# A change to a kernel

A Trainium2 kernel in raw Bass. Each change is traced through the code before it is run; then its result is given, and at the end why.

## The inputs

From the reference program:

~~~python
D_MODEL = 1024
BATCH = 1
SEQ = 512
DEPTH = 2
DEC_BATCH = 8
DEC_SEQ = 1
PAST_LEN = 512
PAGE_SIZE = 128
N_A_LAYERS = DEPTH // 2
N_B_LAYERS = DEPTH - N_A_LAYERS
SSM_EXPAND = 2
SSM_WIDTH = SSM_EXPAND * D_MODEL
SSM_GROUP = 16
SSM_GROUPS = SSM_WIDTH // SSM_GROUP
SSM_STATE = 64
SSM_CHUNK = 128
DT_MIN = 0.001
DT_MAX = 0.1
HEAD_DIM = 64
N_HEADS = D_MODEL // HEAD_DIM
ATTN_WIDTH = N_HEADS * HEAD_DIM
DILATION_GROUPS = ((128, 1), (512, 4), (2048, 16))
N_GROUPS = len(DILATION_GROUPS)
MAX_WINDOW = max(w for w, _ in DILATION_GROUPS)
ALIBI_MAX_EXP = 8.0
RMS_EPS = 1e-6
NEG_INF = -1e30
kernel_name = 'yoco_s5_dilated_alibi_step'
~~~

The reference program's inputs, by name, type and shape:

~~~text
x_prompt: float32 [1, 512, 1024]
x_sample: float32 [8, 1, 1024]
state_s5_re: float32 [1, 8, 128, 64]
state_s5_im: float32 [1, 8, 128, 64]
cache_kv: float32 [8, 512, 2, 16, 64]
a_norm_pre: float32 [1, 1024]
a_w_in: float32 [1, 1024, 4096]
a_lam_re: float32 [1, 128, 64]
a_lam_im: float32 [1, 128, 64]
a_log_dt: float32 [1, 128]
a_b_re: float32 [1, 128, 64, 16]
a_b_im: float32 [1, 128, 64, 16]
a_c_re: float32 [1, 128, 16, 64]
a_c_im: float32 [1, 128, 16, 64]
a_d: float32 [1, 2048]
a_w_glu: float32 [1, 2048, 4096]
a_b_glu: float32 [1, 4096]
a_w_out: float32 [1, 2048, 1024]
a_norm_post: float32 [1, 1024]
kv_norm: float32 [1024]
w_kv: float32 [1024, 2048]
b_norm_pre: float32 [1, 1024]
b_w_in: float32 [1, 1024, 4096]
b_w_out: float32 [1, 1024, 1024]
b_norm_post: float32 [1, 1024]
~~~

## The kernel

This version passes the check below. Parts that the changes do not touch are left out, as marked.

~~~python
import math
from contextlib import ExitStack
import concourse.bass as bass
from concourse import mybir
F32 = mybir.dt.float32
F32R = mybir.dt.float32r
ALU = mybir.AluOpType
ACT = mybir.ActivationFunctionType
AX_X = mybir.AxisListType.X
P = 128
D = 1024
DT = D // P
W2 = 2048
WT = W2 // P
SEQ = 512
NS = 8
TOK = SEQ + NS
CUTS = ((0, 256), (256, TOK))
G = 128
NP = G // 2
CH = 16
ST = 64
L = 8
NC = SEQ // L
EPS = 1e-6
C_FIRST = NC + 1
C_LAST = C_FIRST + NS
# ... lines 28 to 40 left out
    def at(self, name, shape, offset, dtype=F32):
        size = 4
        for n in shape[1:]:
            size *= n
        size = (size + 31) // 32 * 32
        assert self.base + offset + size <= self.end, (name, offset, size, self.end - self.base)
        return self.nc.alloc_sbuf_tensor_at(name, shape, dtype, offset=self.base + offset), offset + size
class Dense:
    def __init__(self, nc, mem, name, units, first):
        def sem(x):
            return nc.alloc_semaphore(f"{name}_{x}")
        self.nc = nc
        self.mem = mem
# ... lines 54 to 57 left out
        self.lo_ready = sem("lo_ready")
        self.unit_read = sem("unit_read")
        self.acc_free = [sem("acc_free0"), sem("acc_free1")]
    def load(self, sp, n, s, block):
        sp.wait_ge(self.lo_ready, n + 1)
        sp.dma_start(self.mem.raw[s][:, :, :], block).then_inc(self.landed[s], 16)
    def split_hi(self, act, n, s, turn):
        act.wait_ge(self.landed[s], 16 * (turn + 1))
        act.wait_ge(self.unit_read, n + 1)
        act.activation(self.mem.wh[s][:, :, :], self.mem.raw[s][:, :, :], ACT.Copy).then_inc(self.hi_ready, 1)
    def split_lo(self, pool, n, s):
        pool.wait_ge(self.hi_ready, n + 1)
        pool.tensor_tensor(self.mem.wl[s][:, :, :], self.mem.raw[s][:, :, :],
                           self.mem.wh[s][:, :, :].bitcast(F32), ALU.subtract).then_inc(self.lo_ready, 1)
    def start(self, pe):
        pe.sem_inc(self.unit_read, 2)
        for a in range(2):
            pe.sem_inc(self.acc_free[a], 1)
    def load_first(self, sp, before=None, total=0):
        for n in range(2):
            if before:
                sp.wait_ge(before.lo_ready, total + n + 1)
# ... lines 80 to 83 left out
    def split_hi_first(self, act, before=None, total=0):
        for n in range(2):
# ... lines 86 to 88 left out
            act.activation(self.mem.wh[n][:, :, :], self.mem.raw[n][:, :, :], ACT.Copy).then_inc(self.hi_ready, 1)
    def split_lo_first(self, pool):
        pool.sem_inc(self.lo_ready, 2)
# ... lines 92 to 95 left out
    def multiply(self, pe, n, s, a, xh, xl, k0, first, last):
        pe.wait_ge(self.lo_ready, n + 3)
        self.products(a, s, xh, xl, k0, first, last)
    def products(self, a, s, xh, xl, k0, first, last, wait_block=None):
        nc, mem = self.nc, self.mem
# ... lines 101 to 110 left out
    def first_tiles(self, pe, xh, xl, wait_block):
        nc, mem = self.nc, self.mem
        for a in range(2):
            pe.wait_ge(self.acc_free[a], 1)
        pe.wait_ge(self.lo_ready, 4)
# ... lines 116 to 124 left out
    def early_tile(self, pe, xh, xl, wait_block):
        for u in range(2):
            pe.wait_ge(self.lo_ready, u + 3)
# ... lines 128 to 139 left out
def paired(eng, start, end, body):
    if start % 2:
        body(start, 1, start // 2)
        start += 1
    if end - start >= 4:
        with eng.Fori(start // 2, end // 2) as h:
            body(2 * h, 0, h)
            body(2 * h + 1, 1, h)
    else:
        for i in range(start, end // 2 * 2):
            body(i, i % 2, i // 2)
    if end % 2:
        body(end - 1, 0, end // 2)
def plan(nc):
    mem = Memory(nc)
    o = 0
    mem.ident, o = mem.at("ident", [P, P], o)
    mem.ones, o = mem.at("ones", [P, P], o)
    mem.vec, o = mem.at("vec", [P, NVEC], o)
    mem.cst, o = mem.at("cst", [P, 8], o)
    o = 2048
    mem.xT, o = mem.at("xT", [P, DT, TOK], o)
    mem.acth_at = o
    mem.acth, o = mem.at("act_hi", [P, WT, TOK], o, F32R)
    mem.actl_at = o
    mem.actl, o = mem.at("act_lo", [P, WT, TOK], o, F32R)
    mem.ring_at = o
    mem.raw, mem.wh, mem.wl = [], [], []
# ... lines 168 to 175 left out
    mem.rest = o
    return mem
class Norm:
    def __init__(self, nc, mem, name, at):
        def sem(x):
            return nc.alloc_semaphore(f"{name}_{x}")
        self.nc, self.mem, self.name = nc, mem, name
        self.sq = []
# ... lines 184 to 190 left out
        self.root, at = mem.at(f"{name}_root", [P, TOK], at)
        self.rstd, at = mem.at(f"{name}_rstd", [P, TOK], at)
# ... lines 193 to 196 left out
    def start(self, pe):
        pe.sem_inc(self.summed, 2)
    def square(self, act, f, q, x):
        act.wait_ge(self.summed, f + 1)
        act.activation(self.sq[q][:, :], x, ACT.Square).then_inc(self.squared, 1)
    def add(self, pe, f, q, first=False, last=False):
        pe.wait_ge(self.squared, f + 1)
        for h, (lo, hi) in enumerate(CUTS):
# ... lines 205 to 209 left out
        for h, (lo, hi) in enumerate(CUTS):
# ... lines 211 to 217 left out
    def apply(self, v, gains, first, n0=0):
        mem = self.mem
        def low(f):
            v.wait_ge(self.act_hi, n0 + f + 1)
            v.tensor_tensor(mem.actl[:, first + f, :], self.tmp[f % 2][:, :],
                            mem.acth[:, first + f, :].bitcast(F32), ALU.subtract).then_inc(self.act_lo, 1)
# ... lines 224 to 232 left out
    def apply_tile(self, v, gains, first, f, n0):
        mem = self.mem
# ... lines 235 to 237 left out
        v.tensor_tensor(mem.actl[:, first + f, :], self.tmp[f % 2][:, :],
                        mem.acth[:, first + f, :].bitcast(F32), ALU.subtract).then_inc(self.act_lo, 1)
        v.wait_ge(self.act_lo, n0 + f + 1)
    def apply_tile_hi(self, act, first, f, n0):
        act.wait_ge(self.scaled, n0 + f + 1)
        act.activation(self.mem.acth[:, first + f, :], self.tmp[f % 2][:, :], ACT.Copy).then_inc(self.act_hi, 1)
    def apply_hi(self, act, first, n0=0):
        for f in range(DT):
            act.wait_ge(self.scaled, n0 + f + 1)
            act.activation(self.mem.acth[:, first + f, :], self.tmp[f % 2][:, :], ACT.Copy).then_inc(self.act_hi, 1)
NB = 8
BG = G // NB
BP = BG // 2
def couple(mem, v, a8, b, src, dst, terms, total, chain, n):
    x, y = (mem.XH[:, :, cols(b, BP), i:i + NC - 1:2] for i in (src, dst))
    for z in range(2):
        a = a8[:, z, :, cols(b, BP)].unsqueeze(3).broadcast_to([P, 2, BP, NC // 2])
        ins = v.tensor_tensor(terms[:, z, :, :, :], x, a, ALU.mult)
    ins.then_inc(chain, 1)
    v.wait_ge(chain, 3 * n + 1)
    v.tensor_tensor(total[:, :, :, :], terms[:, :, 0, :, :], terms[:, :, 1, :, :], ALU.add).then_inc(chain, 1)
    v.wait_ge(chain, 3 * n + 2)
    v.tensor_tensor(y, y, total[:, :, :, :], ALU.add).then_inc(chain, 1)
    v.wait_ge(chain, 3 * n + 3)
def intake(nc, mem, ten, dram):
    R = mem.rest
    mem.XH, o = mem.at("XH", [P, 2, NP, YC], R)
    xh_end = o
# ... lines 266 to 277 stand in the diff
    ust = []
    for s in range(2):
        t, o = mem.at(f"u_out{s}", [P, TOK], o)
        ust.append(t)
    cbd, o = mem.at("c_blockdiag", [P, BP, 2, 2, CH], o)
    skip, o = mem.at("skip_mask", [P, P], o)
    mem.a8, o = mem.at("a8_matrix", [P, 2, 2, NP], o)
    xtok, _ = mem.at("xtok", [P, SEQ // P, D], 2048)
    vrow, a = mem.at("vrow", [NVEC, P], R)
    lam, a = mem.at("lam", [NP, 2, P], a)
    ldt, a = mem.at("ldt", [NP, 2], a)
    dtr, a = mem.at("dtr", [NP, 2], a)
    lrow, a = mem.at("lrow", [NP, 4, P], a)
    ls, a = mem.at("ls", [P, 4, NP], a)
    dw, a = mem.at("disc", [P, 16, NP], a)
    tm, a = mem.at("powtmp", [P, 4, 4, NP], a)
    crow, a = mem.at("c_rows", [P, 2, CH, ST], a)
    xsam, a = mem.at("xsam", [NS, D], a)
    xsq, _ = mem.at("x_squares", [P, D], mem.acth_at)
    diag, a = mem.at("x_scale", [P, SEQ // P, P], a)
    diag_s, a = mem.at("x_scale_sample", [NS, NS], a)
    ssum, a = mem.at("x_sums", [P, 5], a)
    sroot, a = mem.at("x_roots", [P, 5], a)
    srstd, a = mem.at("x_rstd", [P, 5], a)
    xsn, a = mem.at("x_sample_normed", [P, DT, NS], a)
# ... lines 303 to 309 stand in the diff
    t1, a = mem.at("tab_t1", [P, BP, L, CH], a)
    terms, _ = mem.at("pair_terms", [P, 2, 2, BP, NC // 2], a - 4 * BP * L * CH)
    total, _ = mem.at("pair_sum", [P, 2, BP, NC // 2], a)
    t2, a = mem.at("tab_t2", [P, BP, L, CH], a)
    assert a <= mem.actl_at
    tab, a = [], mem.actl_at + DT * TOK * 4
    for s in range(2):
        t, a = mem.at(f"b_tab{s}", [P, BP, 2, P], a)
        tab.append(t)
    assert a <= mem.ring_at
    acc, aux = mem.acc, mem.aux
# ... lines 321 to 323 left out
    dn = Dense(nc, mem, "u_proj", 1, [w[:, :, cols(n)] for n in range(2)])
    mem.z_proj = nxt = Dense(nc, mem, "z_proj", 1, [w[:, :, W2 + P * n:W2 + P * n + P] for n in range(2)])
    with ExitStack() as ctx:
        def sem(x):
            return nc.alloc_semaphore(f"intake_{x}")
        v_in, c_in, h_in, l_in, b_in = (sem(x) for x in ("vec_in", "c_in", "h0_in", "lam_in", "b_in"))
        x_in = [sem(f"x_in{t}") for t in range(5)]
        masks, rows, dve = sem("masks"), sem("rows"), sem("dve_chain")
        dt_ready, l_full, v_full, v_moved = sem("dt_ready"), sem("lam_transposed"), sem("vec_transposed"), sem("vec_moved")
        a_in, a_out = sem("act_ask"), sem("act_done")
        summed, rooted, scale = sem("x_summed"), sem("x_rooted"), sem("x_scale_ready")
        xs_full, xs_scaled, x_full_n = sem("sample_transposed"), sem("sample_scaled"), sem("x_transposed")
        act_hi, act_lo = sem("act_hi"), sem("act_lo")
# ... lines 337 to 343 stand in the diff
        k_full, k_moved, c_mul = sem("k_full"), sem("k_moved"), sem("c_table")
        masked, paired_up = sem("skip_mask"), sem("paired_up")
        x_full, x_free = sem("x_full"), sem("x_free")
        block = ctx.enter_context(nc.Block())
        @block.sync
        def _(sp):
            for ri, name in enumerate(("a_lam_re", "a_lam_im")):
# ... lines 351 to 354 left out
            xp = ten["x_prompt"][0, :, :].rearrange("(c j) d -> j c d", j=L)
# ... lines 356 to 364 left out
            def store_chunks(b, s, turn):
                sp.wait_ge(U_in[s], 160 * turn + 160)
                at = dram["u_chunks"][bass.ds(b, 1), :, :, :].rearrange("b p g n -> (b p) g n")
                sp.dma_start(at, U[s][:, :, NS:UC]).then_inc(chunks_stored[s], 16)
            def store_and_gather(b, s, turn):
# ... lines 370 to 374 left out
                sp.wait_ge(chunks_stored[s], 16 * turn + 16)
                for j in range(L):
                    sp.dma_start(U[s][CH * j:CH * j + CH, :, NS:XC], su_p[j, :, cols(b, BG), :]).then_inc(U_in[s], 16)
                sp.dma_start(U[s][0:CH, :, NS + C_FIRST:UC], su_s[:, cols(b, BG), :]).then_inc(U_in[s], 16)
                sp.dma_start(U[s][P - CH:P, :, 0:NS], su_s[:, cols(b, BG), :]).then_inc(U_in[s], 16)
            sp.sem_inc(u_stored, 32)
            for s in range(2):
                sp.sem_inc(chunks_stored[s], 16)
            load(1)
            for ri, name in enumerate(("state_s5_re", "state_s5_im")):
# ... lines 385 to 391 left out
            paired(sp, 2, NB, batch)
            nxt.load_first(sp, dn, WT)
            store_chunks(NB - 2, 0, NB // 2 - 1)
# ... lines 395 to 402 stand in the diff
            pool.memset(mem.ones[:, :], 1.0)
            pool.memset(ssum[:, :], 1.0)
            pool.memset(mem.cst[:, :], EPS).then_inc(masks, 1)
            pool.wait_ge(masks, 2)
            pool.affine_select(out=mem.ident[:, :], in_=mem.ident[:, :], compare_op=ALU.not_equal, fill=1.0,
# ... lines 408 to 413 left out
            paired(pool, 2, WT, lambda n, q, h: dn.split_lo(pool, n, q))
            nxt.split_lo_first(pool)
        @block.scalar
        def _(act):
# ... lines 418 to 447 left out
            act.activation(mem.acth[:, 0:DT, SEQ:TOK], xsn[:, :, :], ACT.Copy).then_inc(act_hi, 1)
            for f in range(DT):
                high(f)
            def copy_u(m, i, b):
                dn.wait_tile(act, m)
                act.wait_ge(u_stored, 32 * b + 32)
                act.activation(ust[i][:, :], columns(mem.acc[i]), ACT.Copy).then_inc(u_copied, 1)
                act.wait_ge(u_copied, m + 1)
                act.sem_inc(dn.acc_free[i], 1)
            def copy_tab(b, r):
                act.wait_ge(tr_full, 4 * b + r + 1)
                act.activation(tabT[:, 2 * r:2 * r + 2, :, :],
                               aux[r % 2][:, :].rearrange("p (c z m) -> p c z m", c=2, z=2),
                               ACT.Copy).then_inc(tr_free, 1)
            def copy_x(b, r):
# ... lines 463 to 466 left out
                act.activation(mem.Xs[:, :, pair, :].rearrange("p z c n -> p c z n"), x[:, :, :, 0:NS],
                               ACT.Copy).then_inc(x_free, 1)
            def move(b, h):
                for r in range(2 * h, 2 * h + 2):
                    copy_x(b - 1, r)
                for r in range(2 * h, 2 * h + 2):
                    copy_tab(b, r)
            for b in range(2):
                for i in range(2):
                    copy_u(2 * b + i, i, b)
                    dn.split_hi(act, 2 * b + 2 + i, i, b + 1)
            for r in range(4):
                copy_tab(0, r)
# ... lines 480 to 498 stand in the diff
            def link(ins):
                count[0] += 1
                ins.then_inc(dve, 1)
                v.wait_ge(dve, count[0])
            v.wait_ge(dt_ready, 1)
            dtb = dtr[:, :].unsqueeze(2).broadcast_to([NP, 2, ST])
# ... lines 505 to 507 left out
            v.tensor_copy(lrow[:, 2:4, :], lam[:, :, :]).then_inc(rows, 1)
            v.wait_ge(l_full, 1)
            link(v.tensor_copy(ls[:, :, :], aux[2][:, 0:4 * NP].rearrange("p (q c) -> p q c", q=4)))
            v.sem_inc(a_in, 1)
# ... lines 512 to 523 left out
            v.sem_inc(a_in, 1)
# ... lines 525 to 531 left out
            nr, ar, ai, lr, li = dw[:, 8, :], mem.apow[:, 1, 0, :], mem.apow[:, 1, 1, :], ls[:, 2, :], ls[:, 3, :]
# ... lines 533 to 546 left out
            def powers(n):
                ar, ai = mem.apow[:, 1:n + 1, 0, :], mem.apow[:, 1:n + 1, 1, :]
# ... lines 549 to 556 left out
            def coefficients(j):
                ar, ai = mem.apow[:, L - 1 - j, 0, :], mem.apow[:, L - 1 - j, 1, :]
# ... lines 559 to 564 left out
            def low(f):
                v.wait_ge(act_hi, f + 2)
                v.scalar_tensor_tensor(mem.actl[:, f, 0:SEQ], aux[f % 3][:, :], mem.vec[:, V_APRE + f:V_APRE + f + 1],
                                       mem.acth[:, f, 0:SEQ].bitcast(F32), ALU.mult, ALU.subtract).then_inc(act_lo, 1)
# ... lines 569 to 574 left out
            v.tensor_tensor(diag[:, :, :], mem.ident[:, :].unsqueeze(1).broadcast_to([P, 4, P]),
                            srstd[:, 0:4].unsqueeze(2).broadcast_to([P, 4, P]), ALU.mult).then_inc(scale, 1)
            powers(4)
            v.wait_ge(xs_full, 1)
            v.tensor_tensor(xsn[:, :, :], aux[3][:, P:P + DT * NS].rearrange("p (f n) -> p f n", f=DT),
                            mem.vec[:, V_APRE:V_APRE + DT].unsqueeze(2).broadcast_to([P, DT, NS]), ALU.mult).then_inc(xs_scaled, 1)
            v.wait_ge(xs_scaled, 1)
            v.wait_ge(act_hi, 1)
            v.tensor_tensor(mem.actl[:, 0:DT, SEQ:TOK], xsn[:, :, :], mem.acth[:, 0:DT, SEQ:TOK].bitcast(F32),
                            ALU.subtract).then_inc(act_lo, 1)
# ... lines 585 to 590 left out
            def build(b, tab):
# ... lines 592 to 595 left out
                for z in range(2):
# ... lines 597 to 600 left out
                    v.tensor_tensor(tab[:, :, z, :], t1[:, :, :, :].rearrange("p c j i -> p c (j i)"),
                                    t2[:, :, :, :].rearrange("p c j i -> p c (j i)"),
                                    ALU.subtract if z == 0 else ALU.add).then_inc(mul_done, 1)
# ... lines 604 to 610 left out
            v.sem_inc(mul_done, 1)
# ... lines 612 to 618 left out
            v.tensor_reduce(skip[:, P - CH:P], mem.ident[:, :].rearrange("p (g i) -> p i g", i=CH), AX_X,
                            ALU.add).then_inc(masked, 1)
# ... lines 621 to 628 left out
            v.sem_inc(x_free, 2)
# ... lines 630 to 639 left out
            v.sem_inc(tr_free, 2)
# ... lines 641 to 655 left out
                couple(mem, v, mem.a8, b - 1, 1, 2, terms, total, paired_up, b - 1)
            paired(v, 1, NB - 1, batch)
            copy_k(NB - 1)
            v.wait_ge(x_free, 4 * NB - 2)
# ... lines 660 to 665 stand in the diff
            pe.sem_inc(x_full, 8)
            pe.wait_ge(masks, 3)
            pe.wait_ge(rows, 1)
            for q in range(4):
                ins = nc.tensor.transpose(aux[2][:, NP * q:NP * q + NP], lrow[:, q, :], mem.ident[0:NP, 0:NP])
            ins.then_inc(l_full, 1)
            pe.wait_ge(v_in, 16 * 7)
            nc.tensor.transpose(aux[3][:, 0:NVEC], vrow[:, :], mem.ident[0:NVEC, 0:NVEC]).then_inc(v_full, 1)
# ... lines 674 to 695 left out
            flat = brow[:, :, :, :].rearrange("c e p i -> c (e p) i")
# ... lines 697 to 769 left out
            pe.wait_ge(tab_ready, NB)
# ... lines 771 to 777 left out
            pe.wait_ge(dn.acc_free[0], NB + 1)
            nxt.tile(pe, 0, 0, 0, mem.acth, mem.actl)
            first_half(NB, 0, NB // 2 - 1)
            second_half(NB, 0)
def c_table(mem, v, b, t1, t2, out, mul, n):
# ... lines 783 to 786 left out
    for z in range(2):
# ... lines 788 to 792 left out
        if z == 0:
            v.tensor_tensor(out[:, :, 0, :], a, d, ALU.subtract).then_inc(mul, 1)
        else:
            v.scalar_tensor_tensor(out[:, :, 1, :], a, -1.0, d, ALU.mult, ALU.subtract).then_inc(mul, 1)
    v.wait_ge(mul, 6 * n + 7)
def gate_and_scan(nc, mem, ten, dram):
    o = mem.scan_at
    zst = []
    for s in range(2):
        t, o = mem.at(f"z_out{s}", [P, TOK], o)
        zst.append(t)
# ... lines 804 to 823 stand in the diff
            return nc.alloc_semaphore(f"scan_{x}")
# ... lines 825 to 832 stand in the diff
            for s in range(2):
                sp.sem_inc(z_stored[s], 16)
            def store(m, i):
                sp.wait_ge(z_copied, m + 1)
                sp.dma_start(dram["z"][cols(m), :], zst[i][:, :]).then_inc(z_stored[i], 16)
            def tile(m, i, h):
                dn.load(sp, m, i, w[:, :, bass.ds(W2 + m * P, P)])
                store(m - 2, i)
            for i in range(2):
# ... lines 842 to 855 stand in the diff
        @block.scalar
        def _(act):
            def silu(m, i, h):
                dn.wait_tile(act, m)
                act.wait_ge(z_stored[i], 16 * h + 16)
                act.activation(zst[i][:, :], columns(mem.acc[i]), ACT.Silu).then_inc(z_copied, 1)
                act.wait_ge(z_copied, m + 1)
                act.sem_inc(dn.acc_free[i], 1)
# ... lines 864 to 877 stand in the diff
            v.wait_ge(copied, 1)
# ... lines 879 to 886 stand in the diff
                was = mem.XH[:, :, :, 2 * c].unsqueeze(1).broadcast_to([P, 2, 2, NP])
                now = mem.XH[:, :, :, 2 * c + 2]
                v.tensor_tensor(m1[:, :, :, :], was, a16[:, :, :, :], ALU.mult).then_inc(step, 1)
                v.wait_ge(step, 3 * c + 3)
                v.tensor_tensor(m2[:, :, :], m1[:, :, 0, :], m1[:, :, 1, :], ALU.add).then_inc(step, 1)
                v.wait_ge(step, 3 * c + 4)
# ... lines 893 to 937 stand in the diff
    for s in range(2):
        for name, shape, l in (("toeplitz", [P, L, BG * CH], T), ("Uy", [P, BG, YC], U),
                               ("y_chunks", [YC, L, P], Yt)):
# ... lines 941 to 943 left out
    yt.append(mem.at("y_gelu1", [P, TOK], mem.actl_at + (WT - 1) * TOK * 4)[0])
    o = mem.ring_at
    t1, o = mem.at("c_t1", [P, BP, L, CH], o)
    t2, o = mem.at("c_t2", [P, BP, L, CH], o)
    for s in range(2):
        t, o = mem.at(f"c_tab{s}", [P, BP, 2, P], o)
        C8.append(t)
    C8 = [mem.C_early] + [C8[b % 2] for b in range(1, NB)]
    U = mem.U_early + [U[b % 2] for b in range(2, NB)]
# ... lines 953 to 958 stand in the diff
            return nc.alloc_semaphore(f"outputs_{x}")
        t_full, t_moved = sem("toeplitz_full"), sem("toeplitz_moved")
        U_in = [sem("U_in0"), sem("U_in1")]
        y_full, y_moved = sem("y_full"), sem("y_moved")
        r_full = sem("rows_full")
# ... lines 964 to 969 stand in the diff
            for b in range(2, NB):
# ... lines 971 to 979 stand in the diff
        @block.tensor
        def _(pe):
            def toeplitz(m):
                if m:
                    pe.wait_ge(t_moved, m)
                for j in range(L):
                    ins = nc.tensor.transpose(acc[0][:, P * j:P * j + P], mem.kts[:, m, CH * (7 - j):CH * (7 - j) + P],
                                              mem.ident[:, :])
                ins.then_inc(t_full, 1)
            def products(m):
# ... lines 990 to 1002 left out
                for c in range(4):
                    for z in range(2):
                        for e in range(2):
                            q = slice(64 * e, 64 * e + 64)
                            ins = nc.tensor.matmul(aux[2 * s + e][0:YC, P * c:P * c + P], mem.XH[q, z, 4 * m + c, :],
                                                   C8[b][q, 4 * s + c, z, :], start=False, stop=z == 1, skip_group_check=True)
                            if c == 3 and z == 1:
                                ins.then_inc(y_full, 1)
            def rows(m):
                pe.wait_ge(y_moved, 2 * m + 2)
                if m:
                    pe.wait_ge(gel, m)
                nc.tensor.transpose(acc[1][:, 255 + SEQ:256 + TOK], Yt[m % 2][NC:C_LAST, 0, :], mem.ident[NC:C_LAST, NC:C_LAST])
                for j in range(L):
# ... lines 1017 to 1022 stand in the diff
                    toeplitz(m + 1)
# ... lines 1024 to 1029 stand in the diff
        @block.scalar
        def _(act):
            def copy_t(m):
                act.wait_ge(t_full, m + 1)
                if m >= 4:
                    act.wait_ge(y_full, 2 * m - 6)
                act.activation(T[m // 2 % 2][:, :, P * (m % 2):P * (m % 2) + P],
                               acc[0][:, :].rearrange("p (j k) -> p j k", j=L), ACT.Copy).then_inc(t_moved, 1)
            def copy_y(m):
                if m >= 2:
                    act.wait_ge(r_full, m - 1)
                for h in range(2):
                    act.wait_ge(y_full, 2 * m + h + 1)
                    act.activation(Yt[m % 2][:, :, :].rearrange("n j (c e o) -> n e j c o", e=2, o=CH)[:, h, :, :, :],
                                   aux[2 * (m % 2) + h][0:YC, :].rearrange("n (c j o) -> n j c o", c=4, j=L),
                                   ACT.Copy).then_inc(y_moved, 1)
            def gelu(m):
                act.wait_ge(r_full, m + 1)
                act.wait_ge(lo_r, m + 1)
# ... lines 1049 to 1054 stand in the diff
                    copy_t(m + 1)
# ... lines 1056 to 1061 stand in the diff
        def _(v):
            v.sem_inc(lo_r, 2)
            v.sem_inc(mul, 1)
            def build(b):
                if b >= 3:
                    v.wait_ge(y_full, 4 * b - 4)
                c_table(mem, v, b, t1, t2, C8[b], mul, b - 1)
# ... lines 1069 to 1074 stand in the diff
                                ALU.subtract).then_inc(lo_r, 1)
            build(1)
            for b in range(1, NB):
# ... lines 1078 to 1083 stand in the diff
def glu(nc, mem, ten, dram):
    o = mem.rest
    mem.yh, o = mem.at("y_hi", [P, WT, TOK], o, F32R)
    mem.yl, o = mem.at("y_lo", [P, WT, TOK], o, F32R)
    mem.glu_end = o
# ... lines 1089 to 1094 left out
    with ExitStack() as ctx:
        def sem(x):
            return nc.alloc_semaphore(f"gate_{x}")
        dn = mem.glu
        w_out = blocks(ten["a_w_out"][0, :, :])
        mem.a_out = nxt = Dense(nc, mem, "a_out", 2, [w_out[:, 8 * n:8 * n + 8, 0:P] for n in range(2)])
        z_in = [sem("z_in0"), sem("z_in1")]
        gated, prod = sem("gated"), sem("product")
        hi_r, lo_r = sem("hi_ready"), sem("lo_ready")
        block = ctx.enter_context(nc.Block())
        @block.sync
        def _(sp):
# ... lines 1107 to 1113 left out
            sp.sem_inc(prod, 2)
# ... lines 1115 to 1123 left out
        def _(pe):
            paired(pe, 1, 2 * WT, lambda m, a, h: dn.tile(pe, m, a, h, mem.acth, mem.actl))
            nxt.start(pe)
            pe.wait_ge(dn.acc_free[0], WT + 1)
            nxt.early_tile(pe, mem.yh, mem.yl, lambda k: pe.wait_ge(lo_r, k + 3))
        @block.scalar
        def _(act):
            def high(i, s):
                act.wait_ge(prod, i + 3)
                act.activation(mem.yh[:, bass.ds(i, 1), :].rearrange("p o n -> p (o n)"), yt[s][:, :], ACT.Copy).then_inc(hi_r, 1)
            def tile(i, s, h, first=False):
# ... lines 1135 to 1141 left out
                act.activation(sg[s][:, :], columns(mem.acc[0]), ACT.Sigmoid,
                               bias=mem.vec[:, bass.ds(V_BGLU + WT + i, 1)]).then_inc(dn.acc_free[0], 1)
                dn.split_hi(act, 4 * i + 3, 1, 2 * i + 1)
            act.sem_inc(gated, 1)
# ... lines 1146 to 1150 left out
        def _(v):
            def tile(i, s, h):
                dn.wait_tile(v, 2 * i + 1)
                v.wait_ge(dn.acc_free[0], i + 2)
                v.scalar_tensor_tensor(sg[s][:, :], columns(mem.acc[1]), mem.vec[:, bass.ds(V_BGLU + i, 1)],
                                       sg[s][:, :], ALU.add, ALU.mult).then_inc(dn.acc_free[1], 1)
                v.wait_ge(dn.acc_free[1], i + 2)
                v.sem_inc(gated, 1)
# ... lines 1159 to 1163 left out
                v.tensor_tensor(mem.yl[:, at, :].rearrange("p o n -> p (o n)"), yt[s][:, :],
                                mem.yh[:, at, :].rearrange("p o n -> p (o n)").bitcast(F32), ALU.subtract).then_inc(lo_r, 1)
            v.sem_inc(lo_r, 2)
            paired(v, 0, WT, tile)
def residual(nc, mem, name, dn, ten_w, units, xh, xl, gains, o_at, norm_at, natural=False, next_norm=None,
             nxt=None, tokens=None):
    if tokens:
        ot = mem.xT
        xtok, at = mem.at(f"{name}_x", [P, SEQ // P, D], o_at)
        xsam, _ = mem.at(f"{name}_x_sample", [NS, D], at)
    else:
        ot, _ = mem.at(f"{name}_o", [P, DT, TOK], o_at)
    w = blocks(ten_w)
    with ExitStack() as ctx:
        def sem(x):
            return nc.alloc_semaphore(f"{name}_{x}")
# ... lines 1180 to 1230 left out
        def _(pe):
# ... lines 1232 to 1243 left out
            def transpose_x(f):
# ... lines 1245 to 1250 left out
                nc.tensor.transpose(mem.acc[f % 2][:, SEQ:TOK], xsam[:, P * f:P * f + P],
                                    mem.ident[0:NS, 0:NS]).then_inc(x_full, 1)
# ... lines 1253 to 1264 left out
        def _(v):
            def tile(m, a, h):
                dn.wait_tile(v, m)
                x = ot[:, bass.ds(m, 1), :].rearrange("p o n -> p (o n)")
                if natural:
                    v.tensor_copy(x[:, 0:SEQ].rearrange("p (j c) -> p j c", j=L),
                                  columns(mem.acc[a])[:, 0:SEQ].rearrange("p (c j) -> p j c", j=L))
                    v.tensor_copy(x[:, SEQ:TOK], columns(mem.acc[a])[:, SEQ:TOK]).then_inc(dn.acc_free[a], 1)
                else:
                    v.tensor_copy(x, columns(mem.acc[a])).then_inc(dn.acc_free[a], 1)
            paired(v, 0, DT, tile)
            nm.invert(v)
            for f in range(DT):
# ... lines 1278 to 1285 left out
                v.tensor_tensor(mem.xT[:, f, :], old, nm.tmp[f % 2][:, :], ALU.add).then_inc(added, 1)
            v.wait_ge(added, 2 * DT)
def ssm_out(nc, mem, ten, dram):
    mem.kv_norm = Norm(nc, mem, "norm_kv", mem.glu_end + 6 * TOK * 4)
    wk = blocks(ten["w_kv"])
    mem.proj = Dense(nc, mem, "proj", 1, [wk[:, :, cols(n)] for n in range(2)])
# ... lines 1292 to 1304 left out
def mixer(nc, mem, ten, dram):
# ... lines 1306 to 1311 left out
    vT, qT, S, PT = [], [], [], []
# ... lines 1313 to 1316 left out
    knat, _ = mem.at("k_block", [P, 4, D], o)
# ... lines 1318 to 1338 left out
    rows, o = mem.at("sample_rows", [P, P], o)
# ... lines 1340 to 1357 left out
    for n, at in enumerate([x + half * i for i in range(4) for x in (mem.rest, k_end, k_end + 4 * half)] +
                           [s_at, s_at + half, q_at, q_at + half]):
# ... lines 1360 to 1370 left out
    ot, _ = mem.at("attn_out", [P, DT, TOK], mem.acth_at)
    kR, _ = mem.at("k_residue", [P, DT, TOK], mem.acth_at)
    zb, _ = mem.at("zb", [P, DT, TOK], mem.actl_at)
    mem.ylo, _ = mem.at("o_lo", [P, DT, TOK], mem.acth_at, F32R)
    mem.yhi, _ = mem.at("o_hi", [P, DT, TOK], mem.actl_at, F32R)
    acc, aux = mem.acc, mem.aux
    bank = [acc[1][:, 0:512], acc[1][:, 512:1024]]
# ... lines 1378 to 1381 left out
    mem.b_out = nxt = Dense(nc, mem, "b_out", 1, [w_out[:, :, cols(n)] for n in range(2)])
# ... lines 1383 to 1406 left out
    with ExitStack() as ctx:
        def sem(x):
            return nc.alloc_semaphore(f"mix_{x}")
        dn, nm = mem.proj, mem.kv_norm
        kv_ready, t_full, t_moved = sem("kv_ready"), sem("rows_transposed"), sem("rows_moved")
        kv_out, tab_in, kr_ready = sem("kv_stored"), sem("tables_in"), sem("k_residue_ready")
        q_ready, z_raw, z_ready = sem("q_ready"), sem("z_raw"), sem("z_ready")
        s_full, biased, minned = sem("scores"), sem("biased"), sem("row_min")
# ... lines 1415 to 1429 left out
        def _(sp):
# ... lines 1431 to 1445 left out
            def store_new_kv():
                sp.wait_ge(smp_moved, 1)
                out = ten["s_kv"][:, SEQ - 1, :, :, :].rearrange("s z h d -> z s (h d)")
                for z in range(2):
                    for f in range(DT):
                        at = NS * (DT * z + f)
                        sp.dma_start(out[z, :, cols(f)], rows[at:at + NS, :]).then_inc(new_kv, 16)
# ... lines 1453 to 1499 left out
            for n in range(2):
                sp.wait_ge(dn.lo_ready, TILES + n + 1)
                sp.dma_start(mem.raw[n][:, :, :], nxt.first[n]).then_inc(nxt.landed[n], 16)
# ... lines 1503 to 1505 left out
        def _(pool):
            def finish_unit(n):
# ... lines 1508 to 1510 left out
                pool.tensor_tensor(x[:, 2, :], x[:, 2, :], x[:, 3, :], ALU.add).then_inc(scaled, 1)
# ... lines 1512 to 1524 left out
        def _(pe):
# ... lines 1526 to 1545 left out
            def scores(n):
# ... lines 1547 to 1559 left out
                for g in range(2):
                    for half, out in heads:
                        ins = nc.tensor.matmul(out[:, 256 + P * g:256 + P * g + P], q[half, 1 + g, cols(r)],
                                               kR[half, f, cols(r)], start=True, stop=True)
                        if g:
                            ins.then_inc(s_full, 1)
# ... lines 1566 to 1626 left out
            def turn_new_kv():
                pe.wait_ge(kv_ready, 2 * DT)
                nc.tensor.transpose(aux[3][:, 0:P], kvs[:, :, :, :].rearrange("p z f s -> p (z f s)"),
                                    mem.ident[:, :]).then_inc(smp_full, 1)
# ... lines 1631 to 1657 left out
            for t in range(Q0, TILES):
# ... lines 1659 to 1662 left out
                pe.wait_ge(dn.lo_ready, t + 3)
# ... lines 1664 to 1709 left out
        def _(v):
            count = [0]
            def link(ins):
                count[0] += 1
                ins.then_inc(dve, 1)
                v.wait_ge(dve, count[0])
            def kv_tile(m):
# ... lines 1717 to 1725 left out
                v.sem_inc(kv_ready, 1)
# ... lines 1727 to 1732 left out
            def bias(n):
# ... lines 1734 to 1736 left out
                v.wait_ge(s_full, n + 1)
# ... lines 1738 to 1763 left out
            def low(f):
                v.wait_ge(y_hi, f + 1)
                v.tensor_tensor(mem.ylo[:, f, 0:SEQ], ot[:, f, 0:SEQ], mem.yhi[:, f, 0:SEQ].bitcast(F32),
                                ALU.subtract).then_inc(y_lo, 1)
# ... lines 1768 to 1780 left out
            def softmax():
# ... lines 1782 to 1790 left out
                v.sem_inc(d_min, 1)
# ... lines 1792 to 1798 left out
            def normalize():
# ... lines 1800 to 1806 left out
                v.sem_inc(d_norm, 1)
# ... lines 1808 to 1851 left out
            v.tensor_tensor(mem.ylo[:, :, SEQ:TOK], y_s[:, :, :], mem.yhi[:, :, SEQ:TOK].bitcast(F32),
                            ALU.subtract).then_inc(ys_lo, 1)
# ... lines 1854 to 1980 left out
def write_y(nc, mem, ten, dram):
    yo, o = mem.at("y_rows", [P, 4, D], mem.acth_at)
    ys, o = mem.at("y_sample_rows", [NS, D], o)
    acc = mem.acc
    with ExitStack() as ctx:
        def sem(x):
            return nc.alloc_semaphore(f"write_{x}")
# ... lines 1988 to 2031 left out
def trunk(nc, ten, phases=99):
    mem = plan(nc)
# ... lines 2034 to 2038 left out
    with ExitStack() as ctx:
        mem.acc = [ctx.enter_context(nc.psum_tensor(f"acc{a}", [P, 1024], F32)) for a in range(2)]
        mem.aux = [ctx.enter_context(nc.psum_tensor(f"aux{a}", [P, 512], F32)) for a in range(4)]
        mem.cache_moved = nc.alloc_semaphore("cache_moved")
# ... lines 2043 to 2052 left out
    at = 4 * (n % 32)[:, None, None] + np.arange(4)[None, :, None]
# ... lines 2054 to 2069 left out
    arrays, ten = {}, {}
# ... lines 2071 to 2073 left out
        ten[name] = nc.dram_tensor(name, a.shape, mybir.dt.from_np(a.dtype), kind="ExternalInput").ap()
# ... lines 2075 to 2077 left out
        ten[name] = nc.dram_tensor(name, shape, F32, kind="ExternalOutput").ap()
# ... lines 2079 to 2081 left out
~~~

## The check

Each version is built for the chip and then run in the instruction-level simulator with its race detector on. The run must end, and the outputs must be finite and agree with the reference within bounds. A version can fail by a data race, a semaphore race, a deadlock, NaN or inf, wrong values, a read of memory that it has not written, or a refusal by the build. The simulator fills memory that was never written with NaN and refuses most reads of bytes that still belong to an earlier tile. The race detector takes semaphore waits and drains, with what follows from them, as order. Queue order serves between TensorE's matmuls and transposes, except in the row-tile case below; on another engine it does not order a compute instruction's write after an earlier compute instruction's read, whatever the distance. It also counts as data races, when nothing orders them, two engines on one PSUM bank and 32-partition quadrant, reads included; two matmuls from different row tiles of one tiling mode into one bank and quadrant; and two Pool instructions in which different Q7 cores both read or both write the same 16 partitions, the cores being counted from each operand's start partition. A wait on an engine's compute instruction covers its earlier compute instructions. Most reads of SBUF or PSUM bytes last written under another tensor's name are refused, padding included.

## Change 1, to the kernel above

~~~diff
--- before.py
+++ after.py
@@ -266,12 +266,11 @@
     mem.Ct, o = mem.at("Ct", [P, 2, NP, CH], o)
     mem.apow, o = mem.at("apow", [P, L + 1, 2, NP], o)
     mem.kts, o = mem.at("kernel_rows", [P, WT, 2 * P - CH], o)
-    mem.p3_at = o
-    mem.Xs, o = mem.at("Xs", [P, 2, NP, NS], o)
-    mem.scan_at = o
+    mem.p3_at = mem.scan_at = o
     mem.Bt, o = mem.at("Bt", [P, 2, NP, CH], o)
     mem.cb, o = mem.at("cb", [P, L, 2, NP], o)
     U = []
+    mem.ux_at = o
     for s in range(2):
         t, o = mem.at(f"Ux{s}", [P, BG, UC], o)
         U.append(t)
@@ -303,7 +302,11 @@
     a = max(a, R + 4 * NP * YC)
     h0row, a = mem.at("h0row", [NP, 2, NS, P], a)
     assert a <= xh_end
-    mem.C_early, _ = mem.at("c_tab_early", [P, BP, 2, P], 2048)
+    mem.Xs, a = mem.at("Xs", [P, 2, NP, NS], 2048)
+    mem.C_early, a = mem.at("c_tab_early", [P, BP, 2, P], a)
+    mem.so, a = mem.at("state_out", [P, 2, NS, NP], a)
+    mem.srow, _ = mem.at("state_rows", [NP, 2, NS + 1, P], 2048)
+    assert a <= mem.acth_at
     a = mem.acth_at + DT * TOK * 4
     brow, _ = mem.at("b_rows", [P, 2, ST, CH], a)
     tabT, a = mem.at("b_tabT", [P, BP, 2, P], a)
@@ -337,7 +340,7 @@
         b_full, b_moved, c_full, c_moved, h_full, h_moved = sem("b_transposed"), sem("b_moved"), sem("c_transposed"), sem("c_moved"), sem("h0_transposed"), sem("h0_moved")
         zeroed = sem("zeroed")
         u_copied, u_stored = sem("u_copied"), sem("u_stored")
-        chunks_stored = [sem("chunks_stored0"), sem("chunks_stored1")]
+        mem.chunks_stored = chunks_stored = [sem("chunks_stored0"), sem("chunks_stored1")]
         U_in = [sem("U_in0"), sem("U_in1")]
         tab_ready, mul_done = sem("tab_ready"), sem("mul_done")
         tr_full, tr_free = sem("tr_full"), sem("tr_free")
@@ -395,8 +398,6 @@
             store_and_gather(NB - 1, 1, NB // 2 - 1)
             nxt.load_second(sp, [w[:, :, W2 + P * n:W2 + P * n + P] for n in range(2, 4)])
             store_chunks(NB - 1, 1, NB // 2 - 1)
-            for s in range(2):
-                sp.wait_ge(chunks_stored[s], 16 * (NB // 2) + 16)
         @block.gpsimd
         def _(pool):
             pool.memset(mem.ident[:, :], 0.0).then_inc(masks, 1)
@@ -480,19 +481,20 @@
             def batch(b, q, h):
                 for i in range(2):
                     copy_u(2 * b + 2 + i, i, b + 1)
+                    move(b, i)
                     dn.split_hi(act, 2 * b + 4 + i, i, b + 2)
-                    move(b, i)
             paired(act, 1, NB - 2, batch)
             for i in range(2):
                 copy_u(WT - 2 + i, i, NB - 1)
+                move(NB - 2, i)
                 act.wait_ge(nxt.landed[i], 16)
                 act.wait_ge(dn.unit_read, WT + i + 1)
                 act.activation(mem.wh[i][:, :, :], mem.raw[i][:, :, :], ACT.Copy).then_inc(nxt.hi_ready, 1)
-                move(NB - 2, i)
             for i in range(2):
                 move(NB - 1, i)
             for r in range(4):
                 copy_x(NB - 1, r)
+            nxt.split_hi(act, 2, 0, 1)
         @block.vector
         def _(v):
             count = [0]
@@ -660,6 +662,8 @@
             couple(mem, v, mem.a8, NB - 2, 1, 2, terms, total, paired_up, NB - 2)
             v.sem_inc(c_mul, 1)
             c_table(mem, v, 0, t1, t2, mem.C_early, c_mul, 0)
+            v.wait_ge(nxt.lo_ready, 4)
+            nxt.split_lo(v, 2, 0)
         @block.tensor
         def _(pe):
             dn.start(pe)
@@ -804,20 +808,18 @@
     a16, o = mem.at("a16_matrix", [P, 2, 2, NP], o)
     m1, o = mem.at("scan_terms", [P, 2, 2, NP], o)
     m2, o = mem.at("scan_sum", [P, 2, NP], o)
-    so, o = mem.at("state_out", [P, 2, NS + 1, NP], o)
-    s1, o = mem.at("state_t1", [P, NS, NP], o)
-    s2, o = mem.at("state_t2", [P, NS, NP], o)
-    srow, o = mem.at("state_rows", [NP, 2, NS + 1, P], o)
+    sq, o = mem.at("a_squares", [P, 3, NP], o)
+    assert o <= mem.ux_at
     a = mem.acth_at + DT * TOK * 4
     mem.terms, a = mem.at("couple_terms", [P, 2, 2, BP, NC // 2], a)
     mem.total, a = mem.at("couple_sum", [P, 2, BP, NC // 2], a)
+    mem.final_at = a
     terms, total = mem.terms, mem.total
     a, mem.U_early = mem.actl_at + DT * TOK * 4, []
     for s in range(2):
         t, a = mem.at(f"Uy_early{s}", [P, BG, YC], a)
         mem.U_early.append(t)
     a8, a = mem.at("a8_kept", [P, 2, 2, NP], a)
-    aux = mem.aux
     w = blocks(ten["a_w_in"][0, :, :])
     with ExitStack() as ctx:
         def sem(x):
@@ -825,8 +827,7 @@
         dn = mem.z_proj
         z_copied, u_early = sem("z_copied"), sem("u_early")
         z_stored = [sem("z_stored0"), sem("z_stored1")]
-        step, fin, ended, chain, copied = (sem(x) for x in ("step", "final", "states_ready", "coupled", "a8_copied"))
-        s_full, s_free, s_out = sem("rows_full"), sem("rows_moved"), sem("rows_stored")
+        step, chain, copied = (sem(x) for x in ("step", "coupled", "a8_copied"))
         block = ctx.enter_context(nc.Block())
         @block.sync
         def _(sp):
@@ -842,14 +843,11 @@
                 store(i, i)
             paired(sp, 4, WT, tile)
             for s in range(2):
+                sp.wait_ge(mem.chunks_stored[s], 16 * (NB // 2) + 16)
+            for s in range(2):
                 sp.dma_start(mem.U_early[s][:, :, :], dram["u_chunks"][s, :, :, :]).then_inc(u_early, 16)
             for i in range(2):
                 store(WT - 2 + i, i)
-            sp.wait_ge(s_free, 5)
-            for z, (pn, sn) in enumerate((("p_re", "s_re"), ("p_im", "s_im"))):
-                sp.dma_start(ten[pn][0, 0, :, :].rearrange("(c e) p -> c (e p)", e=2), srow[:, z, 0, :]).then_inc(s_out, 16)
-                sp.dma_start(ten[sn][0, :, :, :].rearrange("s (c e) p -> c s (e p)", e=2), srow[:, z, 1:NS + 1, :]).then_inc(s_out, 16)
-            sp.wait_ge(s_out, 64)
             sp.wait_ge(u_early, 32)
             for s in range(2):
                 sp.wait_ge(z_stored[s], 16 * (WT // 2) + 16)
@@ -864,14 +862,15 @@
             def tile(m, i, h):
                 silu(m - 2, i, h - 1)
                 dn.split_hi(act, m, i, h)
-            paired(act, 2, WT, tile)
+            silu(0, 0, 0)
+            paired(act, 3, WT, tile)
             for i in range(2):
                 silu(WT - 2 + i, i, WT // 2 - 1)
         @block.vector
         def _(v):
             for z in range(2):
-                v.tensor_tensor(s1[:, z, :], mem.apow[:, L, z, :], mem.apow[:, L, z, :], ALU.mult)
-            ins = v.tensor_tensor(s1[:, 2, :], mem.apow[:, L, 0, :], mem.apow[:, L, 1, :], ALU.mult)
+                v.tensor_tensor(sq[:, z, :], mem.apow[:, L, z, :], mem.apow[:, L, z, :], ALU.mult)
+            ins = v.tensor_tensor(sq[:, 2, :], mem.apow[:, L, 0, :], mem.apow[:, L, 1, :], ALU.mult)
             ins.then_inc(step, 1)
             couple(mem, v, mem.a8, NB - 1, 1, 2, terms, total, chain, 0)
             v.tensor_copy(a8[:, :, :, :], mem.a8[:, :, :, :]).then_inc(copied, 1)
@@ -879,8 +878,8 @@
             mem.a8 = a8
             v.wait_ge(step, 1)
             for z in range(2):
-                v.tensor_tensor(a16[:, z, z, :], s1[:, 0, :], s1[:, 1, :], ALU.subtract)
-                ins = v.tensor_scalar(a16[:, z, 1 - z, :], s1[:, 2, :], 4.0 * z - 2.0, None, ALU.mult)
+                v.tensor_tensor(a16[:, z, z, :], sq[:, 0, :], sq[:, 1, :], ALU.subtract)
+                ins = v.tensor_scalar(a16[:, z, 1 - z, :], sq[:, 2, :], 4.0 * z - 2.0, None, ALU.mult)
             ins.then_inc(step, 1)
             v.wait_ge(step, 2)
             for c in range(NC // 2):
@@ -893,45 +892,14 @@
                 v.tensor_tensor(now, now, m2[:, :, :], ALU.add).then_inc(step, 1)
                 v.wait_ge(step, 3 * c + 5)
                 if c % 3 == 2:
-                    dn.split_lo(v, c // 3 + 2, c // 3 % 2)
-            count = [0]
-            def link(ins):
-                count[0] += 1
-                ins.then_inc(fin, 1)
-                v.wait_ge(fin, count[0])
-            hr, hi = (mem.XH[:, z, :, C_FIRST:C_LAST].rearrange("p c s -> p s c") for z in range(2))
-            ar = mem.apow[:, 1, 0, :].unsqueeze(1).broadcast_to([P, NS, NP])
-            ai = mem.apow[:, 1, 1, :].unsqueeze(1).broadcast_to([P, NS, NP])
-            for z, (x, y, op) in enumerate(((hr, hi, ALU.subtract), (hi, hr, ALU.add))):
-                v.tensor_copy(so[:, z, 0, :], mem.XH[:, z, :, NC])
-                v.tensor_tensor(s1[:, :, :], x, ar, ALU.mult)
-                link(v.tensor_tensor(s2[:, :, :], y, ai, ALU.mult))
-                link(v.tensor_tensor(s1[:, :, :], s1[:, :, :], s2[:, :, :], op))
-                link(v.tensor_tensor(so[:, z, 1:NS + 1, :], s1[:, :, :],
-                                     mem.Xs[:, z, :, :].rearrange("p c s -> p s c"), ALU.add))
-                dn.split_lo(v, 12 + z, z)
-            v.sem_inc(ended, 1)
+                    dn.split_lo(v, c // 3 + 3, (c // 3 + 3) % 2)
             for b in range(NB // 2):
                 couple(mem, v, mem.a8, b, 0, 1, terms, total, chain, b + 1)
-                if b % 2:
-                    dn.split_lo(v, 14 + b // 2, b // 2)
-            rows = srow[:, :, :, :].rearrange("p z s m -> p (z s) m")
-            for r in range(5):
-                n = min(4, 18 - 4 * r)
-                v.wait_ge(s_full, r + 1)
-                v.tensor_copy(rows[:, 4 * r:4 * r + n, :],
-                              aux[r % 4][0:NP, 0:P * n].rearrange("p (s m) -> p s m", m=P)).then_inc(s_free, 1)
+                if b < 3:
+                    dn.split_lo(v, 13 + b, (13 + b) % 2)
         @block.tensor
         def _(pe):
             paired(pe, 1, WT, lambda m, a, h: dn.tile(pe, m, a, h, mem.acth, mem.actl))
-            pe.wait_ge(ended, 1)
-            flat = so[:, :, :, :].rearrange("p z s c -> p (z s) c")
-            for r in range(5):
-                if r == 4:
-                    pe.wait_ge(s_free, 1)
-                for q in range(4 * r, min(4 * r + 4, 18)):
-                    ins = nc.tensor.transpose(aux[r % 4][0:NP, P * (q % 4):P * (q % 4) + P], flat[:, q, :], mem.ident[:, :])
-                ins.then_inc(s_full, 1)
 def outputs(nc, mem, ten, dram):
     o = mem.p3_at
     T, U, Yt, yt, C8 = [], [], [], [], []
@@ -953,6 +921,10 @@
     w_glu = blocks(ten["a_w_glu"][0, :, :])
     mem.glu = nxt = Dense(nc, mem, "glu", 2, [w_glu[:, 8 * n:8 * n + 8, W2:W2 + P] for n in range(2)])
     assert o <= mem.rest
+    s1, o = mem.at("state_t1", [P, NS, NP], mem.final_at)
+    s2, o = mem.at("state_t2", [P, NS, NP], o)
+    assert o <= mem.acth_at + 4 * 13 * TOK
+    so, srow = mem.so, mem.srow
     acc, aux = mem.acc, mem.aux
     with ExitStack() as ctx:
         def sem(x):
@@ -964,6 +936,9 @@
         mul, tab = sem("mul_done"), sem("tab_ready")
         gel, hi_r, lo_r = sem("gelu_done"), sem("hi_ready"), sem("lo_ready")
         chain = sem("coupled")
+        fin, ended = sem("final"), sem("states_ready")
+        s_full, s_free, s_out = sem("state_rows_full"), sem("state_rows_moved"), sem("state_rows_stored")
+        rows_flat = srow[:, :, :, :].rearrange("p z s m -> p (z s) m")
         block = ctx.enter_context(nc.Block())
         @block.sync
         def _(sp):
@@ -971,9 +946,14 @@
                 if b >= 4:
                     sp.wait_ge(y_full, 4 * b - 4)
                 sp.dma_start(U[b][:, :, :], dram["u_chunks"][b, :, :, :]).then_inc(U_in[b % 2], 16)
+            sp.wait_ge(s_free, 6)
+            for z, (pn, sn) in enumerate((("p_re", "s_re"), ("p_im", "s_im"))):
+                sp.dma_start(ten[pn][0, 0, :, :].rearrange("(c e) p -> c (e p)", e=2), srow[:, z, 0, :]).then_inc(s_out, 16)
+                sp.dma_start(ten[sn][0, :, :, :].rearrange("s (c e) p -> c s (e p)", e=2), srow[:, z, 1:NS + 1, :]).then_inc(s_out, 16)
             sp.wait_ge(mul, 6 * (NB - 1) + 1)
             nxt.load_first(sp)
             nxt.load_second(sp, [w_glu[:, 8 * n:8 * n + 8, 0:P] for n in range(2)])
+            sp.wait_ge(s_out, 64)
         @block.gpsimd
         def _(pool):
             nxt.split_lo_first(pool)
@@ -1017,6 +997,15 @@
                     ins = nc.tensor.transpose(acc[1][:, 256 + NC * j:256 + NC * j + NC], Yt[m % 2][0:NC, j, :],
                                               mem.ident[0:NC, 0:NC])
                 ins.then_inc(r_full, 1)
+            def state_rows(r):
+                pe.wait_ge(ended, 2)
+                if r:
+                    pe.wait_ge(s_free, r)
+                for i, at in enumerate((0, P, 1024 - P)):
+                    z, n = divmod(3 * r + i, NS + 1)
+                    ins = nc.tensor.transpose(acc[1][0:NP, at:at + P],
+                                              so[:, z, n - 1, :] if n else mem.XH[:, z, :, NC], mem.ident[:, :])
+                ins.then_inc(s_full, 1)
             toeplitz(0)
             for m in range(WT):
                 if m + 1 < WT:
@@ -1024,6 +1013,8 @@
                 products(m)
                 if m:
                     rows(m - 1)
+                if 9 <= m < 15:
+                    state_rows(m - 9)
             rows(WT - 1)
             nxt.start(pe)
             nxt.early_tile(pe, mem.acth, mem.actl, lambda k: pe.wait_ge(lo_r, k + 3))
@@ -1049,6 +1040,11 @@
                 act.activation(yt[m % 2][:, :], columns(acc[1]), ACT.Gelu_apprx_tanh).then_inc(gel, 1)
                 act.wait_ge(gel, m + 1)
                 act.activation(mem.acth[:, m, :], yt[m % 2][:, :], ACT.Copy).then_inc(hi_r, 1)
+            def copy_state_rows(r):
+                act.wait_ge(s_full, r + 1)
+                act.activation(rows_flat[:, 3 * r:3 * r + 2, :],
+                               acc[1][0:NP, 0:2 * P].rearrange("p (s m) -> p s m", m=P), ACT.Copy)
+                act.activation(rows_flat[:, 3 * r + 2, :], acc[1][0:NP, 1024 - P:1024], ACT.Copy).then_inc(s_free, 1)
             copy_t(0)
             for m in range(WT):
                 if m + 1 < WT:
@@ -1056,6 +1052,8 @@
                 copy_y(m)
                 if m:
                     gelu(m - 1)
+                if 9 <= m < 15:
+                    copy_state_rows(m - 9)
             nxt.split_hi_first(act)
             gelu(WT - 1)
         @block.vector
@@ -1069,6 +1067,21 @@
                 v.sem_inc(tab, 1)
                 if b <= NB // 2:
                     couple(mem, v, mem.a8, b + 3, 0, 1, mem.terms, mem.total, chain, b - 1)
+            count = [0]
+            def link(ins):
+                count[0] += 1
+                ins.then_inc(fin, 1)
+                v.wait_ge(fin, count[0])
+            def final(z):
+                hr, hi = (mem.XH[:, y, :, C_FIRST:C_LAST].rearrange("p c s -> p s c") for y in range(2))
+                x, y, op = ((hr, hi, ALU.subtract), (hi, hr, ALU.add))[z]
+                ar = mem.apow[:, 1, 0, :].unsqueeze(1).broadcast_to([P, NS, NP])
+                ai = mem.apow[:, 1, 1, :].unsqueeze(1).broadcast_to([P, NS, NP])
+                v.tensor_tensor(s1[:, :, :], x, ar, ALU.mult)
+                link(v.tensor_tensor(s2[:, :, :], y, ai, ALU.mult))
+                link(v.tensor_tensor(s1[:, :, :], s1[:, :, :], s2[:, :, :], op))
+                link(v.tensor_tensor(so[:, z, :, :], s1[:, :, :], mem.Xs[:, z, :, :].rearrange("p c s -> p s c"), ALU.add))
+                v.sem_inc(ended, 1)
             def low(m):
                 v.wait_ge(hi_r, m + 1)
                 v.tensor_tensor(mem.actl[:, m, :], yt[m % 2][:, :], mem.acth[:, m, :].bitcast(F32),
@@ -1078,6 +1091,8 @@
                 low(2 * b - 2)
                 if b + 1 < NB:
                     build(b + 1)
+                if b in (3, 4):
+                    final(b - 3)
                 low(2 * b - 1)
             for m in range(WT - 2, WT):
                 low(m)
~~~

### Trace

**Step 1. Hunks.**
- Intake, space: `Xs` moves to 2048, `C_early` follows it, then `so`; `srow` starts at 2048. `p3_at` equals `scan_at`.
- Intake: `chunks_stored` is kept on `mem` and its wait moves to the scan's sync engine. Scalar `move` goes ahead of `split_hi`. z_proj unit 2 is split in intake.
- Scan: `sq` replaces `s1`, the final-state work leaves, and split indices shift by one.
- Outputs: `s1`, `s2` at `final_at`; `final(z)` on Vector; `state_rows` on TensorE into `acc[1]`; `copy_state_rows` on Scalar; state stores on sync.

**Step 2. Space at 2048.** `Xs` is 2·64·8·4 = 4096 bytes, 2048 to 6144. `C_early` is 8·2·128·4 = 8192, to 14336. `so` is 2·8·64·4 = 4096, to 18432. `acth_at` is 2048 + 8·520·4 = 18688, so the assertion holds with 256 bytes spare. `srow` is 2·9·128·4 = 9216, 2048 to 11264, over `Xs` and part of `C_early` but clear of `so`.

**Step 3. Can `Xs` hit a live `xtok`?** `xtok` fills 2048 to 18432. `copy_x` runs on Scalar after `copy_u`, whose `dn.wait_tile` waits for projection products. Those need the activations made from `xtok`, so the x transposes are earlier on TensorE. The exact lines are left out, but the dependency closes it.

**Step 4. Scan area.** z_out 2·2080 = 4160, a16 1024, m1 1024, m2 512, sq 768: 7488 bytes. `Bt` alone is 8192, so `o <= mem.ux_at` holds and chunk stores still reading `Ux` are untouched. The sync engine waits for `16 * (NB // 2) + 16` on each `chunks_stored` before reading `u_chunks` back.

**Step 5. Do the z_proj splits count right?** Intake: `split_lo_first` adds 2, units 0 and 1 bring `lo_ready` to 4, and `nxt.split_lo(v, 2, 0)` makes it 5. Its `hi_ready >= 3` comes from two first splits plus `nxt.split_hi(act, 2, 0, 1)`. That one needs `unit_read >= 3`: 2 at start plus unit 0, multiplied by `nxt.tile(pe, 0, ...)`. Scan: c = 2, 5, ..., 29 gives units 3 to 12, slots 1, 0, ..., 0; b = 0, 1, 2 gives 13, 14, 15. Scalar does `silu(0, 0, 0)`, then 3 to 15. No unit is missed or doubled, and `load` of unit 4 needs `lo_ready` 5, which exists.

**Step 6. Moved `move`.** In `batch`, `move(b, i)` now precedes the split of unit 2b+4+i. It waits for TensorE table and x work of batches b−1 and b. Much of that TensorE loop is left out, so whether it needs the delayed unit first cannot be read here; the printed lines show no cycle.

**Step 7. `s1`, `s2` bytes.** `final_at` is 16640 + 4096 + 2048 = 22784 past `acth_at`; `s2` ends at 26880, below 4·13·520 = 27040. They lie on `acth` tiles 10 to 12. `gelu(10)` writes tile 10 after `lo_r >= 11`. `lo_r` starts at 2, so that needs `low(8)`, issued at b = 5 after `final(1)` at b = 4. Couple terms lie on tiles 8 to 10; `gelu(8)` needs `low(6)`, after the last couple in `build(4)`. Both overlaps are ordered.

**Step 8. `srow` over `Xs` and `C_early`.** Scalar writes `srow` after `s_full >= 1`. TensorE raised it after `ended >= 2`, so both finals have read `Xs`, and after the products of m = 0 and 1 that read `C_early`. Six rounds of three fill rows 0 to 17, and `s_free >= 6` gates the stores. `s_out` is waited to 64 for four DMAs. The `divmod` picks z and n correctly: q = 9 is z = 1, n = 0, the `XH` column `NC`.

**Step 9. Is `acc[1]` free when `state_rows` writes it?** `acc[1]` is 1024 fp32 columns, two banks. `rows(m-1)` writes columns 256 to 775, touching both. `gelu(m-1)` reads `columns(acc[1])`, the same 520 columns, on all partitions, after `act.wait_ge(r_full, m)`. `state_rows(r)` writes partitions 0 to 63, columns 0 to 255 (first bank) and 896 to 1023 (second bank). The columns are disjoint from the gelu's, but banks and quadrants 0 and 1 are shared. The Trainium skill's PSUM page says that two engines on one bank and quadrant collide even at disjoint columns.

Take m = 9. TensorE issues `rows(8)`, raising `r_full` to 9, then `state_rows(0)`. Its only wait is `pe.wait_ge(ended, 2)`; `if r:` skips the other. Scalar's `gelu(8)` starts once `r_full >= 9` and `lo_r >= 9`, the latter from `low(6)`. Vector runs `low(6)`, `build(5)`, `final(1)`, then raises `ended`. Does `ended` imply that `gelu(8)` finished? Vector waits there for `hi_r >= 7`, that is `gelu(6)`, and `build(5)` waits for `y_full >= 16`. `gelu(8)` is in neither chain. The `gel` wait of `rows(8)` is `gel >= 8`, which is `gelu(7)`. So nothing orders the transposes of `state_rows(0)` after the read by `gelu(8)`.

Middle trip, m = 12, r = 3: `s_free >= 3` comes from `copy_state_rows(2)` in Scalar's trip m = 11, before `gelu(11)`. The gap stays open. At m = 14, r = 5 it is the same with `gelu(13)`. The unseen part of `products` cannot help, since it runs before `rows(m-1)`, which `gelu(m-1)` itself follows.

**Step 10. The other direction.** In trip m+1, `rows(m)` waits for `y_moved >= 2m+2` and `gel >= m`. Both are met before `copy_state_rows(m-9)`, which stands after `gelu(m-1)` on Scalar. The printed toeplitz wait, `t_moved >= m+2`, is also met by an earlier copy. The printed lines therefore leave `rows(m)` free to write both banks while Scalar reads the state rows; the hidden `products` waits cannot be read.

**Step 11. Weighing.** Space, overlays and split counts hold. Step 9 is a missing order in every trip from 9 to 14, resting only on printed lines apart from the definition of `columns`, and any column range matching what `rows` writes lies in the same banks. Step 10 is a second gap of the same kind. No deadlock or wrong value is visible ahead of it. The expected first failure is a PSUM bank conflict on `acc[1]` between a TensorE state transpose and Scalar's gelu read, reported as a data race.

Verdict before the run: it fails with a data race (chance of passing: 5 in 100).

### Result

The version failed with a data race.

~~~text
PsumBankConflict: PSUM bank conflict (core 0): PE WRITE(acc1) and the earlier Activation READ(acc1) both use PSUM bank 2, partitions 0-31, and nothing orders them: the earlier instruction is Activation instruction #234 and engine PE is only synchronized with Activation instructions through #229.
Prior Instruction I-4582 : ACT Activation wait:S[outputs_lo_ready]>=9 out=[dt.float32@y_gelu0_3514_set:[[520, 128], [1, 520]]] in=[dt.float32@acc1_set+256:[[1024, 128], [1, 520]], 0, 1, 0] func=ActivationFunctionType.Gelu_apprx_tanh  update:S[outputs_gelu_done]++1
Current Instruction I-4026 :  PE Matmult wait:S[outputs_states_ready]>=2 out=[dt.float32@acc1_set:[[1024, 64], [1, 128]]] in=[dt.float32@ident_49_set:[[128, 128], [1, 128]], dt.float32@XH_62_set+64:[[9344, 128], [73, 64]]] start_tensor_calc=True stop_tensor_calc=True is_transpose=True tile_size=(128, 64) tile_position=(0, 0) 
~~~

## Trying a fix

Step 9 found it: the TensorE transpose waiting on `ended` (`outputs_states_ready` >= 2) is `state_rows(0)`; Activation #234, waiting on `lo_r` >= 9, is `gelu(8)`, while PE knows only #229. `state_rows` must wait on `gel`; step 10's reverse gap needs `s_free` in `rows`.

~~~diff
--- before.py
+++ after.py
@@ -991,4 +991,6 @@
             def rows(m):
                 pe.wait_ge(y_moved, 2 * m + 2)
+                if 9 <= m < 15:
+                    pe.wait_ge(s_free, m - 8)
                 if m:
                     pe.wait_ge(gel, m)
@@ -1000,4 +1002,5 @@
             def state_rows(r):
                 pe.wait_ge(ended, 2)
+                pe.wait_ge(gel, r + 9)
                 if r:
                     pe.wait_ge(s_free, r)
~~~

`gel` reaches `r + 9` with `gelu(r + 8)`, whose `rows` precede `state_rows(r)` and whose `lo_r` needs only `low(r + 6)`. `rows(m)` then waits for `copy_state_rows(m - 9)`, whose transposes stand one trip earlier. Both directions on `acc[1]` close, and no printed wait forms a cycle. What remains is a second fault in the moved state work or the left-out lines that the conflict hid; overlays and counts traced clean. Chance of passing: 86 in 100.

The patched version passed the check.

The run confirms that the two waits together clear the check; neither was tested alone, and the patched version was not run on a chip. The patch cures the fault: `gel` orders the transposes after the gelu's read, `s_free` the next `rows` after the state copy. It gives up any overlap there between TensorE's writes and Scalar's reads of `acc[1]`, and it makes the wait under `if r:` redundant.

## Why change 1 failed

The rule that decides the case stands in the check and in the Trainium skill's PSUM page: accesses by two engines are guarded by bank and quadrant, not by address. Before the change the state transposes went to `aux` in the scan, whose Scalar code reads no PSUM tensor but `acc`, so no Scalar read shared their banks there.

A run on a chip could go wrong: the PSUM page reports measured errors and mostly wrong data for colliding reads, disjoint columns included. Whether these two overlap in time on a chip was not run.

The trace in hindsight. The verdict before the run was right. Step 9 decided it and holds. Rechecked: 256 bytes spare in step 2, 7488 in step 4, units 3 to 12 then 13 to 15 in step 5, `s2` ending at 26880 in step 7.

Step 10's second gap, `rows(m)` against `copy_state_rows(m-9)`, is not in the message; the printed lines support it as likely, with the `products` waits hidden. The patched version closes it with its `s_free` wait, but no run shows whether the check would have reported it.

Steps 3 and 6 rest partly on left-out lines. The patch leaves that code alone, so the pass shows no fault there that the check can find, though it does not prove the order that the trace assumed.

To carry over. When new transposes are placed in unused columns of a PSUM tensor that another engine reads, check that the wait before them covers the latest read of the same bank and quadrant, and that the next writer waits for the new reads too.
